# A change to a kernel

A Trainium2 kernel in raw Bass for eight cores. Each change is traced through the code before it is run; then its result is given, and at the end why.

## The inputs

From the reference program:

~~~python
D_MODEL = 1024
BATCH = 1
SEQ = 256
DEPTH = 1
GRID_W = 64
CTX_LEN = 256
HEAD_DIM = 64
D_MIX = D_MODEL
NA_HEADS = (D_MIX // 2) // HEAD_DIM
NA_WIDTH = NA_HEADS * HEAD_DIM
NA_WIN_R = 8
NA_WIN_C = 16
DIFF_QK = HEAD_DIM
DIFF_V = 2 * DIFF_QK
DIFF_HEADS = (D_MIX - NA_WIDTH) // DIFF_V
DIFF_WIDTH = DIFF_HEADS * DIFF_V
DIFF_QK_WIDTH = 2 * DIFF_HEADS * DIFF_QK
QKV_WIDTH = 3 * NA_WIDTH + 2 * DIFF_QK_WIDTH + DIFF_WIDTH
Q_BLOCK = 128
ROPE_THETA = 10000.0
PEER_HEADS = 8
PEER_NKEYS = 128
PEER_EXPERTS = PEER_NKEYS * PEER_NKEYS
PEER_QDIM = 256
PEER_TOPK = 16
TOKEN_BLOCK = 128
N_MOD = 6
EPS = 1e-6
kernel_name = "hybrid_natten_diffattn_peer_block"
_drawn_inputs = setup_inputs
def setup_inputs(seed: int = 0) -> dict:
    key = jax.random.key(seed)
    ks = jax.random.split(key, 16)
    nrm = lambda k, shape, s: s * jax.random.normal(k, shape, jnp.float32)
    return {
        "x": nrm(ks[0], (BATCH, SEQ, D_MODEL), 1.0),
        "c": nrm(ks[1], (BATCH, D_MODEL), 1.0),
        "ctx": nrm(ks[2], (BATCH, CTX_LEN, D_MODEL), 1.0),
        "c_ctx": nrm(ks[3], (D_MODEL,), 1.0),
        "w_ada": nrm(ks[4], (DEPTH, D_MODEL, N_MOD * D_MODEL), 0.5 * D_MODEL ** -0.5),
        "b_ada": nrm(ks[5], (DEPTH, N_MOD * D_MODEL), 0.02),
        "g_norm": 1.0 + nrm(ks[6], (DEPTH, 4, D_MODEL), 0.02),
        "w_in": nrm(ks[7], (DEPTH, D_MODEL, QKV_WIDTH), D_MODEL ** -0.5),
        "na_rel_bias": nrm(ks[8], (DEPTH, NA_HEADS, 2 * NA_WIN_R - 1, 2 * NA_WIN_C - 1), 0.1),
        "diff_lambda": nrm(ks[9], (DEPTH, 4, DIFF_QK), 0.1),
        "diff_subln": 1.0 + nrm(ks[10], (DEPTH, DIFF_V), 0.02),
        "w_out": nrm(ks[11], (DEPTH, D_MIX, D_MODEL), D_MIX ** -0.5),
        "peer_wq": nrm(ks[12], (DEPTH, D_MODEL, PEER_HEADS * PEER_QDIM), D_MODEL ** -0.5),
        "peer_keys": nrm(ks[13], (DEPTH, PEER_HEADS, 2, PEER_NKEYS, PEER_QDIM // 2), (PEER_QDIM // 2) ** -0.5),
        "peer_u": nrm(ks[14], (DEPTH, PEER_EXPERTS, D_MODEL), D_MODEL ** -0.5),
        "peer_v": nrm(ks[15], (DEPTH, PEER_EXPERTS, D_MODEL), D_MODEL ** -0.5),
    }
def setup_inputs(seed=0):
    import zlib
    import numpy as np
    out = dict(_drawn_inputs(seed))
    spreads = {}
    factors = {'na_rel_bias': 3.813, 'diff_lambda': 2.72}
    for name, (base, spread) in spreads.items():
        noise = np.random.default_rng([zlib.crc32(name.encode()), seed]).standard_normal(out[name].shape)
        drawn = base * np.exp(spread * noise) if base else spread * noise
        out[name] = __import__('jax').numpy.asarray(drawn.astype(out[name].dtype))
    for name, factor in factors.items():
        out[name] = (out[name] * factor).astype(out[name].dtype)
    return out
~~~

## The kernel

This version passes the check below. Parts that the changes do not touch are left out, as marked.

~~~python
import concourse.bass as bass
from concourse import mybir
from contextlib import ExitStack
NCORES = 8
D = 1024
T = 256
CTX = 256
LC = T + CTX
P = 128
NC = D // P
HD = 64
GRID_W = 64
WIN_C = 16
WIN_R = 8
ROWS = T // GRID_W
NA_HEADS = 8
DIFF_HEADS = 4
LAMBDA_INIT = 0.2
EPS = 1e-6
SCALE = HD ** -0.5
PH = 8
NK = 128
TOPK = 16
TOP8 = 8
NMOD = 6
MASKED = -1e30
REMOVED = -3.0e38
NQ = T // NCORES
QCOLS = GRID_W // NCORES
WCOLS = QCOLS + WIN_C
NWIN = ROWS * WCOLS
NKEYS = CTX + NWIN
NA_TILES = 3
TILES = LC // P
X_ORDER = [CTX // P] + [t for t in range(TILES) if t != CTX // P]
REP = P // NQ
ADA_N = 512
ADA_BLOCKS = NMOD * D // ADA_N
ADA_ORDER = [0, 2, 1, 3, 4, 5, 8, 9, 6, 7, 10, 11]
RING = 4
UNITS = 2 * NC
KRING = 4
GT1, SC2, SH2, GT2 = 4, 6, 8, 10
SLOTS = 2 * TOPK
GBUF = 15
HALVED = 2
WHOLE = SLOTS - HALVED
C_ID, C_HM, C_I16, C_G0, C_LN, C_BIN, C_ONE, C_ALL, C_LAM, C_END = (
    0, 128, 140, 156, 164, 165, 181, 182, 183, 187)
Q_COS, Q_SIN, Q_END = 0, P, 3 * P
R_COS, R_SIN, R_MASK, R_END = 0, 256, 512, 512 + NWIN
class Steps:
    def __init__(self, eng, sem):
        self.eng, self.sem, self.n = eng, sem, 0
    def add(self, ins):
        ins.then_inc(self.sem, 1)
        self.n += 1
    def wait(self):
        self.eng.wait_ge(self.sem, self.n)
    def link(self, ins):
        self.add(ins)
        self.wait()
def pieces():
    ada = [(f"ada{n}", P, 4 * ADA_N) for n in range(2 * ADA_BLOCKS)]
    keyed = [(f"wk{k}", P, 8 * P) for k in range(UNITS // 2)]
    x = [(f"x{t}", P, D) for t in X_ORDER]
    wqa, wo, wq = ([(f"{name}{k}", P, n * D) for k in range(of)]
                   for name, of, n in (("wqa", 2, 4), ("wo", 2, 4), ("wq", 4, 4)))
    gain = [(f"gain{k}", REP, D) for k in range(3)]
    return (x + [("cst", P, C_END + 2 * NC)] + ada[0:4] + keyed[0:1] + ada[4:6] + keyed[1:2] + ada[6:2 * GT1] + keyed[2:4]
            + [("rotq", NQ, Q_END), ("b", 8, ADA_N), gain[0], ("tab", HD // 2, R_MASK), ("mask", P, NWIN)] + wqa + keyed[4:]
            + ada[2 * GT1:2 * SC2] + [("bias", P, 2 * NWIN), wo[0]] + ada[2 * SC2:2 * SC2 + 2] + wq[1:2]
            + ada[2 * SC2 + 2:2 * SH2] + [gain[1], ("wv", P, NC * D), wo[1]] + ada[2 * SH2:2 * SH2 + 2] + wq[0:1]
            + ada[2 * SH2 + 2:2 * GT2] + wq[2:] + [("keys", P, 2 * PH * NK), gain[2]] + ada[2 * GT2:])
def program(nc, in_d, uv_d, out_d):
    f32, f32r, u32 = mybir.dt.float32, mybir.dt.float32r, mybir.dt.uint32
    ALU = mybir.AluOpType
    ACT = mybir.ActivationFunctionType
    AX = mybir.AxisListType.X
# ... lines 80 to 84 left out
    with whole:
        def on(name, shape, dt=f32, stack=whole):
            return stack.enter_context(nc.sbuf_tensor(name, shape, dt))
        def sem(name):
            return whole.enter_context(nc.semaphore(name))
# ... lines 90 to 104 left out
        PHT = place5[:, TILES * D:TILES * D + NC * 3 * P].rearrange("p (c n) -> p c n", c=NC)
# ... lines 106 to 108 left out
        rotq = on("rotq", [P, Q_END])
        rep = on("rep", [P, P])[:, :]
        tab = on("tab", [P, R_END])
        brow = on("brow", [8, ADA_N])
        bias = on("bias", [P, 2, P])
        cT = cst[:, C_END:].rearrange("p (c m) -> p c m", m=2)
        cS = on("cS", [P, NC, NQ])
# ... lines 116 to 119 left out
        stat = on("stat", [P, 32])
# ... lines 121 to 127 left out
        sh2 = on("sh2", [P, D])
        gg2 = on("gg2", [P, T])
        kT = on("kT", [P, 4, LC])
        yg, h2 = (kT[:, 2 * k:2 * k + 2, :].rearrange("p a n -> p (a n)") for k in range(2))
# ... lines 132 to 140 left out
        x1s = in_keys[:, 10 * P:12 * P]
        fo = attn
        qtmp = place2[:, 0:2 * T].rearrange("p (k n) -> p k n", k=2)
        Qz = place2[:, D:2 * D].rearrange("p (m b n) -> p m b n", m=4, b=2)
        E = place2[:, 2 * D:4 * D].rearrange("p (u n) -> p u n", u=4)
        PT = place2[:, 0:TILES * 3 * P].rearrange("p (a n) -> p a n", a=TILES)
# ... lines 147 to 160 left out
        expf = on("expf", [P, 2, TOPK])
        expert = on("expert", [P, SLOTS], u32)
        last_uvf, last_uv = abf[:, 0, 0:2 * HALVED + 1], ab[:, 0, 0:2 * HALVED + 1]
        gate = on("gate", [P, 2, TOPK])
        gsum = on("gsum", [P, 2])
        dots = on("dots", [P, SLOTS])
        gelu = on("gelu", [P, SLOTS])
        wS = bias[:, 0, :].rearrange("p (k t) -> p k t", k=4)
        PB = [whole.enter_context(nc.psum_tensor(f"PB{b}", [P, 512], f32)) for b in range(8)]
        xq_copied, tab_copied, rotq_loaded, rotq_copied, rotq_set, rep_ready = map(
# ... lines 171 to 180 left out
        wq_loaded = [sem(f"wq_loaded{k}") for k in range(4)]
        last_ready, v_gathered = sem("last_ready"), [sem(f"v_gathered{k}") for k in range(HALVED + 1)]
        sh2_rows_ready, sh2_ready, hN_copied = sem("sh2_rows_ready"), sem("sh2_ready"), [
            sem("hN_copied_even"), sem("hN_copied_odd")]
        gathered = [sem(f"gathered{k}") for k in range(GBUF)]
        dve_step, pool_step = sem("dve_step"), sem("pool_step")
        zeroed, gg1_zeroed, g2m_zeroed, pad_zeroed, silu_done, brow_ready = map(
# ... lines 188 to 206 left out
            sem, ["x1_ready", "x1sq_done", "x1var_ready", "x1rms_ready", "x1s_ready", "h2_ready", "h2T_done",
                  "h2T_copied"])
        pq_done, pq_copied, pqT_done, pqT_copied, s_done = map(
            sem, ["pq_done", "pq_copied", "pqT_done", "pqT_copied", "s_done"])
        expert_ready, best_ready, gexp_done, gate_ready = map(
            sem, ["expert_ready", "best_ready", "gexp_done", "gate_ready"])
        dot_done, gelu_done, w_ready, row_used = map(sem, ["dot_done", "gelu_done", "w_ready", "row_used"])
        fsq_done, fsum_done, eps_set, froot_done, out_ready, out_stored = map(
            sem, ["fsq_done", "fsum_done", "eps_set", "froot_done", "out_ready", "out_stored"])
        ident = cst[:, C_ID:C_ID + P]
        sel = rep[:, 0:2]
        lat = rep[:, 0:1].to_broadcast([P, P])
        heads_of = cst[:, C_HM:C_HM + 12].rearrange("p (k h) -> p k h", k=3)
        iota16 = cst[:, C_I16:C_I16 + TOPK]
        cosq = rotq[:, Q_COS:Q_SIN]
        sinq = rotq[:, Q_SIN:Q_END].rearrange("p (b n) -> p b n", b=2)
        SCORE_BANK = [5, 6, 7, 4]
        S_X, S_NMAX, S_RSUM, S_RINV, S_CF, S_ATT, S_Y, S_X1, S_F = 0, 4, 8, 12, 16, 17, 19, 24, 28
        def shift(c, m):
            j = 8 * (c // 4) + c % 4
            return modc[:, j:j + 1, m]
        def units_of(b):
            return 5 + b if b < 4 else 2 * b + 2
        def late_bank(b):
            return (3, 2) if b <= SC2 else (2, 3) if b == SH2 + 1 else (6, 7)
        block = whole.enter_context(nc.Block(no_gpsimd_drain=True))
        def gather_buffer(k):
            place, j = ((place13, k), (place2, k - 8), (place5, k - 12))[(k >= 8) + (k >= 12)]
            return place[:, j * 2 * D:(j + 1) * 2 * D]
        @block.sync
        def _(sp):
            def load_ada(first, last):
                for n in range(first, last):
                    if n >= RING:
                        sp.wait_ge(ada_used, n - RING + 1)
                    sp.dma_start(ada[:, n % RING, :, :].rearrange("p c n -> p (c n)"), at[f"ada{n}"]).then_inc(ada_loaded[n % RING], 16)
            for t in X_ORDER:
                sp.dma_start(xN[:, t, :], at[f"x{t}"]).then_inc(x_loaded[t], 16)
            sp.dma_start(cst[:, :], at["cst"]).then_inc(cst_loaded, 16)
            def load_wk(k):
                sp.dma_start(wk[:, 2 * k:2 * k + 2, :, :].rearrange("p u c n -> p (u c n)"),
                             at[f"wk{k}"]).then_inc(wk_loaded[k], 16)
            load_ada(0, 4)
            load_wk(0)
            load_ada(4, 6)
            load_wk(1)
            load_ada(6, 2 * GT1)
            load_wk(2)
            load_wk(3)
            sp.dma_start(rotq[0:NQ, :], at["rotq"]).then_inc(rotq_loaded, 16)
            sp.dma_start(brow[:, :], at["b"]).then_inc(brow_loaded, 16)
            sp.wait_ge(gg1_zeroed, 1)
            sp.dma_start(gg1[0:P:NQ, :], at["gain0"]).then_inc(g1_loaded, 16)
            sp.dma_start(tab[0:HD // 2, 0:R_MASK], at["tab"]).then_inc(tab_loaded, 16)
            sp.dma_start(tab[:, R_MASK:R_END], at["mask"]).then_inc(mask_loaded, 16)
            for k in range(2):
                sp.dma_start(wqa[:, 4 * k:4 * k + 4, :].rearrange("p c n -> p (c n)"), at[f"wqa{k}"]).then_inc(wqa_loaded[k], 16)
            for k in range(4, UNITS // 2):
                load_wk(k)
            load_ada(2 * GT1, 2 * SC2)
            sp.dma_start(bias[:, :, 0:NWIN], at["bias"].rearrange("p (a n) -> p a n", a=2)).then_inc(bias_loaded, 16)
            sp.wait_ge(k_units, units_of(3))
            sp.dma_start(wo[:, 0:4, :].rearrange("p c n -> p (c n)"), at["wo0"]).then_inc(wo_loaded[0], 16)
            load_ada(2 * SC2, 2 * SC2 + 2)
            def load_wq(k):
                sp.dma_start(wq[k // 2][:, 2 * (k % 2):2 * (k % 2) + 2, :].rearrange("p c n -> p (c n)"),
                             at[f"wq{k}"]).then_inc(wq_loaded[k], 16)
            sp.wait_ge(q_done, 1)
            load_wq(1)
            load_ada(2 * SC2 + 2, 2 * SH2)
            sp.wait_ge(k_units, UNITS)
            sp.wait_ge(g2m_zeroed, 1)
            sp.dma_start(g2m[0:P:NQ, :], at["gain1"]).then_inc(g2_loaded, 16)
            sp.dma_start(wv.rearrange("p c n -> p (c n)"), at["wv"]).then_inc(wv_loaded, 16)
            sp.dma_start(wo[:, 4:8, :].rearrange("p c n -> p (c n)"), at["wo1"]).then_inc(wo_loaded[1], 16)
            load_ada(2 * SH2, 2 * SH2 + 2)
            sp.wait_ge(ph_done, NC)
            load_wq(0)
            sp.wait_ge(att_done, 1)
            load_ada(2 * SH2 + 2, 2 * GT2)
            load_wq(2)
            load_wq(3)
            sp.dma_start(keys.rearrange("p r n -> p (r n)"), at["keys"]).then_inc(keys_loaded, 16)
            sp.wait_ge(h2_ready, 2)
            sp.dma_start(g2m[0:P:NQ, :], at["gain2"]).then_inc(g3_loaded, 16)
            load_ada(2 * GT2, 2 * ADA_BLOCKS)
            sp.wait_ge(out_ready, 1)
            sp.dma_start(out_d, fo[:, :]).then_inc(out_stored, 16)
            sp.wait_ge(out_stored, 16)
        @block.gpsimd
        def _(pool):
            own = Steps(pool, pool_step)
            def inverse_root(out, of, ready, done, count=1):
                pool.wait_ge(ready, count)
                nc.gpsimd.tensor_tensor(out, of, mhalf[:, 0:out.shape[1]], ALU.pow).then_inc(done, 1)
            nc.gpsimd.memset(cS[:, :, :], 0.0).then_inc(zeroed, 1)
            nc.gpsimd.memset(gg1[:, :], 0.0).then_inc(gg1_zeroed, 1)
            own.link(nc.gpsimd.memset(mhalf[:, :], -0.5))
            inverse_root(xrms[:, :], stat[:, S_X:S_X + TILES], xvar_ready, xrms_ready)
            for c in range(NC):
                pool.wait_ge(xT_copied, c + 1)
                pool.wait_ge(mod_ready, c // 4 + 1)
                nc.gpsimd.tensor_scalar(hT[:, c, 0:CTX], hT[:, c, 0:CTX], g1c[:, c, 1:2], shift(c, 1),
                                        ALU.mult, ALU.add).then_inc(hc_ready, 1)
            for m in range(2):
                pool.wait_ge(kmul_done, m + 1)
                nc.gpsimd.tensor_tensor(kT[:, 2 * m, CTX:], ktmp[:, 0, :], ktmp[:, 1, :], ALU.subtract)
                nc.gpsimd.tensor_tensor(kT[:, 2 * m + 1, CTX:], ktmp[:, 2, :], ktmp[:, 3, :],
                                        ALU.add).then_inc(k_roped, 1)
            pool.wait_ge(q_done, 1)
            nc.gpsimd.memset(E[:, 2:4, NKEYS:NA_TILES * P], 0.0).then_inc(pad_zeroed, 1)
            pool.wait_ge(bias_loaded, 16)
            pool.wait_ge(mask_loaded, 16)
            nc.gpsimd.tensor_tensor(bias[:, :, 0:NWIN], bias[:, :, 0:NWIN],
                                    tab[:, None, R_MASK:R_MASK + NWIN].to_broadcast([P, 2, NWIN]),
                                    ALU.add).then_inc(bias_ready, 1)
            pool.wait_ge(k_units, UNITS)
            nc.gpsimd.memset(g2m[:, :], 0.0).then_inc(g2m_zeroed, 1)
            inverse_root(arms[:, 0:1], stat[:, S_ATT + 1:S_ATT + 2], attvar_ready, attrms_ready)
            inverse_root(arms[:, 1:2], stat[:, S_Y + 3:S_Y + 4], yvar_ready, yrms_ready)
            inverse_root(arms[:, 2:3], stat[:, S_X1 + 3:S_X1 + 4], x1var_ready, x1rms_ready)
            def gather_part(s, at, first, parts, done):
                n = 2 * D // parts
                nc.gpsimd.indirect_dma_start(
                    out=gather_buffer(s % GBUF)[:, first:first + n], out_offset=None,
                    in_=uv_d.rearrange("e (k n) -> (e k) n", k=parts),
                    in_offset=bass.IndirectOffsetOnAxis(ap=last_uv[:, at:at + 1], axis=0)).then_inc(done, 16)
            for s in range(SLOTS):
                if s % TOP8 == 0:
                    pool.wait_ge(expert_ready, s // TOP8 + 1)
                if s == NC // 2:
                    pool.wait_ge(s_done, 2)
                if s >= GBUF:
                    pool.wait_ge(row_used, s - GBUF + 1)
                    pool.wait_ge(dot_done, s - GBUF + 1)
                if s < WHOLE:
                    nc.gpsimd.indirect_dma_start(
                        out=gather_buffer(s % GBUF), out_offset=None, in_=uv_d[:, :],
                        in_offset=bass.IndirectOffsetOnAxis(ap=expert[:, s:s + 1], axis=0)
                    ).then_inc(gathered[s % GBUF], 16)
                elif s == WHOLE:
                    pool.wait_ge(last_ready, 1)
                    gather_part(s, 0, 0, 2, gathered[s % GBUF])
                else:
                    gather_part(s, s - WHOLE, 0, 2, gathered[s % GBUF])
            for s in range(WHOLE, SLOTS - 1):
                gather_part(s, HALVED + s - WHOLE, D, 2, v_gathered[s - WHOLE])
            for k in range(2):
                gather_part(SLOTS - 1, 2 * HALVED - 1 + k, D + k * D // 2, 4, v_gathered[HALVED - 1 + k])
        @block.scalar
        def _(act):
            for t in X_ORDER:
                act.wait_ge(x_loaded[t], 16)
                nc.scalar.activation(hT[:, 2 * t:2 * t + 2, :].rearrange("p c t -> p (c t)"), xN[:, t, :],
                                     ACT.Square, accum_out=stat[:, S_X + t:S_X + t + 1]).then_inc(xsq_done, 1)
            act.wait_ge(cst_loaded, 16)
            act.wait_ge(zeroed, 1)
            nc.scalar.activation(cS[:, :, 0:2], cT[:, :, :], ACT.Silu).then_inc(silu_done, 1)
            for g in range(REP):
                ins = nc.scalar.copy(rep[NQ * g:NQ * (g + 1), :].rearrange("p (h n) -> p h n", h=REP),
                                     ident[0:NQ, None, 0:NQ].to_broadcast([NQ, REP, NQ]))
            ins.then_inc(rep_ready, 1)
            for c in range(NC):
                act.wait_ge(xT_done, c + 1)
                nc.scalar.copy(hT[:, c, :], PB[c % 4][:, :]).then_inc(xT_copied, 1)
            def key_weights_hi(first, last):
                for u in range(first, last):
                    act.wait_ge(wk_loaded[u // 2], 16)
                    if u >= KRING:
                        act.wait_ge(k_units, u - KRING + 1)
                    nc.scalar.copy(wk_hi[:, u % KRING, :, :], wk[:, u, :, :]).then_inc(wk_hi_ready, 1)
            def tokens_hi(first, last):
                for c in range(first, last):
                    act.wait_ge(hl_ready, c + 1)
                    act.wait_ge(hc_ready, c + 1)
                    nc.scalar.copy(h_hi[:, c, :], hT[:, c, :]).then_inc(h_hi_ready, 1)
# ... lines 383 to 400 left out
            def copy_kn(first, last):
                for b in range(first, last):
                    act.wait_ge(k_units, units_of(4 + b))
                    nc.scalar.copy(kTn[:, b, 0:NKEYS], PB[b % 2][:, 0:NKEYS]).then_inc(kn_copied, 1)
                    if b < 2:
                        key_weights_hi(12 + 2 * b, 14 + 2 * b)
            def copy_h(first, last):
                for t in range(first, last):
                    act.wait_ge(hN_done, 2 * t + 1)
                    nc.scalar.copy(hN[:, t, 0:512], PB[5][:, :]).then_inc(hN_copied[0], 1)
            def exps(u):
                n = LC if u < 2 else NKEYS
                act.wait_ge(max_ready, u + 1)
                nc.scalar.activation(E[:, u, 0:n], PB[SCORE_BANK[u]][:, 0:n], ACT.Exp,
                                     bias=stat[:, S_NMAX + u:S_NMAX + u + 1],
                                     accum_out=stat[:, S_RSUM + u:S_RSUM + u + 1]).then_inc(exp_done, 1)
            act.wait_ge(k_roped, 2)
            copy_kn(0, 2)
# ... lines 419 to 432 left out
            act.wait_ge(att_done, 1)
            nc.scalar.activation(PB[3][:, 0:P], PB[0][:, 0:P], ACT.Square, scale=stat[:, S_RINV:S_RINV + 1],
                                 accum_out=stat[:, S_ATT:S_ATT + 1]).then_inc(attsq_done, 1)
            act.wait_ge(yp_done, 1)
            nc.scalar.copy(ypS[:, 0:512], PB[2][:, :]).then_inc(yp_copied, 1)
            for k in range(2):
                act.wait_ge(y_done, k + 1)
                nc.scalar.activation(PB[k][:, :], PB[4 + k][:, :], ACT.Square,
                                     accum_out=stat[:, S_Y + k:S_Y + k + 1]).then_inc(ysq_done, 1)
            def shift_rows(k):
                act.wait_ge(ada_used, 2 * (SH2 + k) + 2)
                act.wait_ge(bc_done, SH2 + k - 1 - GT1)
                nc.scalar.copy(rows[:, k, :], PB[late_bank(SH2 + k)[0]][:, :]).then_inc(sh2_rows_ready, 1)
            def shift_columns(k):
                act.wait_ge(bc_done, SH2 + k - GT1 + 1)
                nc.scalar.copy(sh2[:, 512 * k:512 * (k + 1)], PB[late_bank(SH2 + k)[1]][:, :]).then_inc(sh2_ready, 1)
            shift_rows(0)
            for k in range(2):
                act.wait_ge(x1_ready, k + 1)
                nc.scalar.activation(PB[k][:, :], x1[:, 512 * k:512 * (k + 1)], ACT.Square,
                                     accum_out=stat[:, S_X1 + k:S_X1 + k + 1]).then_inc(x1sq_done, 1)
            shift_rows(1)
            shift_columns(0)
            shift_columns(1)
            act.wait_ge(h2T_done, 1)
            nc.scalar.copy(h2T, PB[0][:, 0:NC * NQ].rearrange("p (c t) -> p c t", c=NC)
                           ).then_inc(h2T_copied, 1)
            act.wait_ge(pq_done, 1)
            for e in range(2):
                nc.scalar.copy(qN[:, 2 * P * e:2 * P * (e + 1)], PB[1][:, 2 * P * e:2 * P * (e + 1)]
                               ).then_inc(pq_copied, 1)
            for e in range(2):
                act.wait_ge(pqT_done, e + 1)
                nc.scalar.copy(qTp[:, 2 * e:2 * e + 2, :], PB[2 + 2 * e][:, 0:2 * P].rearrange("p (j n) -> p j n", j=2)
                               ).then_inc(pqT_copied, 1)
            for g in range(REP):
                part = slice(NQ * g, NQ * (g + 1))
                ins = nc.scalar.copy(x1s[part, :], x1[part, T * g:T * (g + 1)])
            ins.then_inc(x1s_ready, 1)
            act.wait_ge(best_ready, 1)
            nc.scalar.activation(gate[:, :, :], gate[:, :, :], ACT.Exp).then_inc(gexp_done, 1)
            for s in range(SLOTS):
                act.wait_ge(dot_done, s + 1)
                nc.scalar.activation(gelu[:, s:s + 1], dots[:, s:s + 1], ACT.Gelu).then_inc(gelu_done, 1)
            nc.scalar.activation(lam[:, 2:3], mhalf[:, 0:1], ACT.Sqrt, scale=-2.0)
            act.wait_ge(row_used, SLOTS)
            nc.scalar.activation(PB[1][:, 0:T], PB[4][:, 0:T], ACT.Square,
                                 accum_out=stat[:, S_F:S_F + 1]).then_inc(fsq_done, 1)
            act.wait_ge(fsum_done, 1)
            act.wait_ge(eps_set, 1)
            nc.scalar.activation(stat[:, S_F + 1:S_F + 2], PB[0][:, 0:1], ACT.Sqrt, scale=1.0 / D,
                                 bias=stat[:, S_F + 2:S_F + 3]).then_inc(froot_done, 1)
        @block.vector
        def _(dve):
            own = Steps(dve, dve_step)
            v = nc.vector
            def mean_square(out, sums, n, ready):
                v.tensor_scalar(out, sums, 1.0 / n, EPS, ALU.mult, ALU.add).then_inc(ready, 1)
            v.memset(stat[:, S_F + 2:S_F + 3], EPS).then_inc(eps_set, 1)
            v.memset(rotq[2 * NQ:P, Q_COS:Q_SIN], SCALE)
            v.memset(rotq[2 * NQ:P, Q_SIN:Q_END], 0.0).then_inc(rotq_set, 1)
            dve.wait_ge(x_loaded[X_ORDER[0]], 16)
            for g in range(REP):
                ins = v.tensor_copy(xq[NQ * g:NQ * (g + 1), :], xN[0:NQ, X_ORDER[0], :])
            ins.then_inc(xq_copied, 1)
            dve.wait_ge(xsq_done, TILES)
            mean_square(stat[:, S_X:S_X + TILES], stat[:, S_X:S_X + TILES], D, xvar_ready)
            dve.wait_ge(xrms_ready, 1)
            for t in range(TILES):
                v.tensor_scalar(xN[:, t, :], xN[:, t, :], xrms[:, t:t + 1], None, ALU.mult).then_inc(xn_ready, 1)
            def ada_rows(b, bank):
                dve.wait_ge(ada_used, 2 * b + 2)
                if 2 <= b < GT1:
                    dve.wait_ge(modc_done, b - 1)
                elif b >= GT1 + 2:
                    dve.wait_ge(bc_done, b - 1 - GT1)
                if b >= GT1:
                    dve.wait_ge(g1_loaded if b < SC2 else g2_loaded if b < SH2 else g3_loaded, 16)
                    gain = (gg1 if b < SC2 else g2m)[:, 512 * (b % 2):512 * (b % 2 + 1)]
                    ins = v.tensor_tensor(rows[:, b % 2, :], PB[bank][:, :], gain, ALU.mult)
                else:
                    ins = v.tensor_copy(rows[:, b % 2, :], PB[bank][:, :])
                ins.then_inc(rows_ready, 1)
            def token_rest(c):
                dve.wait_ge(h_hi_ready, c + 1)
                v.tensor_tensor(h_lo[:, c, :], hT[:, c, :], h_hi[:, c, :].bitcast(f32), ALU.subtract
                                ).then_inc(h_lo_ready, 1)
            def key_weights_rest(first, last):
                for u in range(first, last):
                    dve.wait_ge(wk_hi_ready, u + 1)
                    v.tensor_tensor(wk_lo[:, u, :, :], wk[:, u, :, :], wk_hi[:, u % KRING, :, :].bitcast(f32),
                                    ALU.subtract).then_inc(wk_lo_ready, 1)
# ... lines 525 to 542 left out
            def tokens_rest(first, last):
                for c in range(first, last):
                    dve.wait_ge(hl_ready, c + 1)
                    dve.wait_ge(hc_ready, c + 1)
                    token_rest(c)
# ... lines 548 to 592 left out
            def maximum(u):
                dve.wait_ge(scored, u + 1)
                v.tensor_reduce(stat[:, S_NMAX + u:S_NMAX + u + 1], PB[SCORE_BANK[u]][:, 0:LC if u < 2 else NKEYS],
                                AX, ALU.max, negate=True).then_inc(max_ready, 1)
            ada_rows(GT1, late_bank(GT1)[0])
            key_weights_rest(12, 16)
# ... lines 599 to 609 left out
            def late(b):
                k = b - GT1
                cols = slice(512 * (k % 2), 512 * (k % 2 + 1))
                dve.wait_ge(bc_done, k + 1)
                src = PB[late_bank(b)[1]]
                if b < GT2:
                    dst = gg1 if b < SC2 else g2m
                    ins = v.tensor_copy(dst[:, cols], src[:, :])
                else:
                    for g in (2 * (k % 2), 2 * (k % 2) + 1):
                        part = slice(NQ * g, NQ * (g + 1))
                        ins = v.tensor_copy(gg2[part, :], src[part, T * (g % 2):T * (g % 2 + 1)])
                ins.then_inc(late_ready, 1)
            late(GT1)
            ada_rows(GT1 + 1, late_bank(GT1)[0])
            late(GT1 + 1)
            def copy_h(first, last):
                for t in range(first, last):
                    dve.wait_ge(hN_done, 2 * t + 2)
                    v.tensor_copy(hN[:, t, 512:], PB[6][:, :]).then_inc(hN_copied[1], 1)
# ... lines 630 to 687 left out
            def greatest(e, ranks, lists):
                for j in range(2):
                    own.add(v.max(m16[:, 2 * e + j, ranks], lists[j]))
                own.wait()
                for j in range(2):
                    own.add(v.max_index(i16[:, 2 * e + j, ranks], m16[:, 2 * e + j, ranks], lists[j]))
                own.wait()
                own.add(v.tensor_copy(ijf[:, 2 * e:2 * e + 2, ranks], i16[:, 2 * e:2 * e + 2, ranks]))
            def sums(e, out, n):
                own.link(v.tensor_tensor(out.rearrange("p (a b) -> p a b", b=n),
                                         m16[:, 2 * e, 0:n, None].to_broadcast([P, n, n]),
                                         m16[:, 2 * e + 1, None, 0:n].to_broadcast([P, n, n]), ALU.add))
# ... lines 700 to 731 left out
            v.tensor_tensor(gate[:, :, :], best[:, :, :], best[:, :, 0:1].to_broadcast([P, 2, TOPK]),
                            ALU.subtract).then_inc(best_ready, 1)
            dve.wait_ge(gexp_done, 1)
            own.link(v.tensor_reduce(gsum[:, :], gate[:, :, :], AX, ALU.add))
            own.link(v.reciprocal(gsum[:, :], gsum[:, :]))
            own.link(v.tensor_tensor(gate[:, :, :], gate[:, :, :], gsum[:, :, None].to_broadcast([P, 2, TOPK]),
                                     ALU.mult))
            gates = gate[:, :, :].rearrange("p e k -> p (e k)")
            last_experts = expf[:, 1, TOPK - HALVED:TOPK]
            own.add(v.tensor_scalar(last_uvf[:, 0:HALVED], last_experts, 2.0, None, ALU.mult))
            own.add(v.tensor_scalar(last_uvf[:, HALVED:2 * HALVED - 1], last_experts[:, 0:HALVED - 1], 2.0, 1.0,
                                    ALU.mult, ALU.add))
            for k in range(2):
                own.add(v.tensor_scalar(last_uvf[:, 2 * HALVED - 1 + k:2 * HALVED + k],
                                        last_experts[:, HALVED - 1:HALVED], 4.0, 2.0 + k, ALU.mult, ALU.add))
            own.wait()
            v.tensor_copy(last_uv, last_uvf).then_inc(last_ready, 1)
            def weigh(s):
                dve.wait_ge(gelu_done, s + 1)
                if s >= 4:
                    dve.wait_ge(row_used, s - 3)
                v.tensor_scalar(wS[:, s % 4, :], rep[:, 0:NQ], gelu[:, s:s + 1], gates[:, s:s + 1],
                                ALU.mult, ALU.mult).then_inc(w_ready, 1)
            for s in range(SLOTS):
                dve.wait_ge(gathered[s % GBUF], 16 * (s // GBUF + 1))
                if s:
                    dve.wait_ge(dot_done, s)
                v.tensor_tensor_reduce(products, gather_buffer(s % GBUF)[:, 0:D], h2, 1.0, 0.0, ALU.mult, ALU.add,
                                       accum_out=dots[:, s:s + 1]).then_inc(dot_done, 1)
                if s:
                    weigh(s - 1)
                if s == 2:
                    for b in (GT2, GT2 + 1):
                        ada_rows(b, late_bank(b)[0])
                        late(b)
            weigh(SLOTS - 1)
            dve.wait_ge(fsq_done, 1)
            dve.wait_ge(late_ready, 6)
            dve.wait_ge(x1s_ready, 1)
            own.add(v.tensor_tensor(fo[:, :], PB[4][:, 0:T], gg2[:, :], ALU.mult))
            dve.wait_ge(froot_done, 1)
            own.link(v.reciprocal(arms[:, 3:4], stat[:, S_F + 1:S_F + 2]))
            v.scalar_tensor_tensor(fo[:, :], fo[:, :], arms[:, 3:4], x1s[:, :], ALU.mult, ALU.add
                                   ).then_inc(out_ready, 1)
        @block.tensor
        def _(pe):
            mm = nc.tensor.matmul
            groups = [slice(NQ * g, NQ * (g + 1)) for g in range(REP)]
            pe.wait_ge(cst_loaded, 16)
            def ada_block(b, bank):
                for half in range(2):
                    n = 2 * b + half
                    pe.wait_ge(ada_loaded[n % RING], 16 * (n // RING + 1))
                    for g in range(4):
                        c = 4 * half + g
                        last = mm(PB[bank][groups[g], :], cS[:, c, :], ada[:, n % RING, g, :],
                                  start=(half == 0), stop=(half == 1))
                    last.then_inc(ada_used, 1)
                    if half == 0 and b >= GT1:
                        k = b - GT1
                        for g in range(REP):
                            part = slice(P * g, P * (g + 1))
                            mm(PB[bank][groups[g], part], ident[0:8, k:k + 1].to_broadcast([8, NQ]),
                               brow[:, part], start=False, stop=False)
            def mod_columns(b):
                pe.wait_ge(rows_ready, b + 1)
                if b == 0:
                    pe.wait_ge(rep_ready, 1)
                for e in range(4):
                    col = 2 * (4 * b + e)
                    last = mm(PB[6][:, col:col + 2], rows[:, b % 2, e * P:(e + 1) * P], sel, start=True, stop=True)
                last.then_inc(modc_done, 1)
            def late_columns(b):
                if SH2 <= b < GT2:
                    pe.wait_ge(sh2_rows_ready, b - SH2 + 1)
                else:
                    pe.wait_ge(rows_ready, b + 1 if b < SH2 else b - 1)
                if GT1 < b <= SH2:
                    pe.wait_ge(late_ready, b - GT1)
                elif b > GT2:
                    pe.wait_ge(late_ready, b - GT1 - 2)
                mm(PB[late_bank(b)[1]][:, :], lat, rows[:, b % 2, :], start=True, stop=True).then_inc(bc_done, 1)
            def late_block(b):
                ada_block(b, late_bank(b)[0])
                late_columns(b)
            def keys_unit(u):
                b, half = (u % 4, u // 4) if u < 8 else (u // 2, u % 2)
                bank = b if b < 4 else b % 2
                if u == 0:
                    pe.wait_ge(xT_copied, NC)
                elif b >= 4 and half == 0:
                    if b < 6:
                        pe.wait_ge(kmul_done, 1)
                    else:
                        pe.wait_ge(kn_copied, b - 5)
                n = LC if b < 4 else NKEYS
                pe.wait_ge(wk_hi_ready, u + 1)
                pe.wait_ge(wk_lo_ready, u + 1)
                for e in range(4):
                    c = 4 * half + e
                    if b == 0:
                        pe.wait_ge(h_hi_ready, c + 1)
                        pe.wait_ge(h_lo_ready, c + 1)
                    mm(PB[bank][:, 0:n], wk_hi[:, u % KRING, e, :], h_hi[:, c, 0:n], start=(c == 0), stop=False)
                    mm(PB[bank][:, 0:n], wk_hi[:, u % KRING, e, :], h_lo[:, c, 0:n], start=False, stop=False)
                    last = mm(PB[bank][:, 0:n], wk_lo[:, u, e, :], h_hi[:, c, 0:n], start=False,
                              stop=(c == NC - 1))
                last.then_inc(k_units, 1)
            def keys_block(b):
                keys_unit(2 * b)
                keys_unit(2 * b + 1)
            def turn_x(first, last_c):
                for c in range(first, last_c):
                    if c >= 4:
                        pe.wait_ge(xT_copied, c - 3)
                    for t in range(TILES):
                        last = nc.tensor.transpose(PB[c % 4][:, t * P:(t + 1) * P], xN[:, t, c * P:(c + 1) * P],
                                                   ident)
                    last.then_inc(xT_done, 1)
# ... lines 851 to 867 left out
            pe.wait_ge(lam_ready, 1)
            mm(PB[7][:, 0:2], cst[:, C_ALL:C_ALL + 1].to_broadcast([P, P]), lam[:, 2:4], start=True, stop=True
               ).then_inc(lam_dot, 1)
            for u in range(4, 8):
                keys_unit(u)
            def turn_h(first, last_n):
                for n in range(first, last_n):
                    if n >= 2:
                        pe.wait_ge(hN_copied[n % 2], n // 2)
                    t = n // 2
                    for e in range(4):
                        last = nc.tensor.transpose(PB[5 + n % 2][:, e * P:(e + 1) * P],
                                                   hT[:, 4 * (n % 2) + e, t * P:(t + 1) * P], ident)
                    last.then_inc(hN_done, 1)
            def scores(u):
                n = LC if u < 2 else NKEYS
                out = PB[SCORE_BANK[u]]
                for b in range(2):
                    src = kT[:, 2 * u + b, :] if u < 2 else kTn[:, 2 * (u - 2) + b, :]
                    last = mm(out[:, 0:n], Qz[:, u, b, :], src[:, 0:n], start=(b == 0), stop=(b == 1 and u < 2))
                if u >= 2:
                    last = mm(out[:, CTX:NKEYS], ident, bias[:, u - 2, 0:NWIN], start=False, stop=True)
                last.then_inc(scored, 1)
            own_tokens = slice(CTX, CTX + NQ)
            for c in range(NC):
                pe.wait_ge(wqa_loaded[c // 4], 16)
                for g in range(REP):
                    last = mm(PB[4][groups[g], 0:T], hT[:, c, own_tokens], wqa[:, c, T * g:T * (g + 1)],
                              start=(c == 0), stop=(c == NC - 1))
            last.then_inc(q_done, 1)
# ... lines 898 to 925 left out
            def turn_probs(k, source, tiles):
                for t in range(tiles):
                    last = nc.tensor.transpose(PB[k][:, t * P:(t + 1) * P], E[:, source, t * P:(t + 1) * P], ident)
                last.then_inc(pT_done, 1)
# ... lines 930 to 941 left out
            for c in range(NC):
# ... lines 943 to 945 left out
                for t in (0, 3, 1, 2):
                    n = 3 * P if t < 3 else P
                    last = mm(out[:, 0:n], hN[:, t, c * P:(c + 1) * P], PT[:, t, 0:n], start=(t == 0), stop=(t == 2))
                last.then_inc(ph_done, 1)
                if c == 1:
# ... lines 951 to 953 left out
            for c in range(NC):
                pe.wait_ge(ph_copied[c % 2], c // 2 + 1)
                for bank, n, heads, at in ((0, P, 0, 0), (1, HD, P, 4 * P), (2, HD, 2 * P, 4 * P + HD)):
                    for g in range(REP):
                        last = mm(PB[bank][groups[g], 0:n], PHT[:, c, heads + NQ * g:heads + NQ * (g + 1)],
                                  wv[:, c, at + P * g:at + P * g + n], start=(c == 0), stop=(c == NC - 1))
            last.then_inc(att_done, 1)
# ... lines 961 to 968 left out
            for half in range(2):
                for k in range(2):
                    for g in range(REP):
                        last = mm(PB[2 + half][groups[g], :], attT[:, k, NQ * g:NQ * (g + 1)],
                                  wo[:, 4 * k + g, 512 * half:512 * (half + 1)], start=(k == 0), stop=(k == 1))
            last.then_inc(yp_done, 1)
            late_columns(SC2 + 1)
            pe.wait_ge(yp_copied, 2)
            for half in range(2):
                mm(PB[4 + half][:, :], rep, ypS[:, 512 * half:512 * (half + 1)], start=True, stop=True
                   ).then_inc(y_done, 1)
            for b in (SH2, SH2 + 1):
# ... lines 981 to 986 left out
                                           ident[0:NQ, 0:NQ])
            last.then_inc(h2T_done, 1)
            pe.wait_ge(h2T_copied, 1)
            for c in range(NC):
                pe.wait_ge(wq_loaded[c // 2], 16)
                for g in range(REP):
                    last = mm(PB[1][groups[g], :], h2T[:, c, :], wq[c // 4][:, c % 4, 512 * g:512 * (g + 1)],
                              start=(c == 0), stop=(c == NC - 1))
            last.then_inc(pq_done, 1)
            for e in range(2):
                pe.wait_ge(pq_copied, e + 1)
                for j in range(2):
                    at = (2 * e + j) * P
                    last = nc.tensor.transpose(PB[2 + 2 * e][:, j * P:(j + 1) * P], qN[:, at:at + P], ident)
                last.then_inc(pqT_done, 1)
            pe.wait_ge(keys_loaded, 16)
            for e in range(2):
                pe.wait_ge(pqT_copied, e + 1)
                for j in range(2):
                    for g in range(REP):
                        last = mm(PB[3 + 2 * e][groups[g], j * NK:(j + 1) * NK],
                                  qTp[:, 2 * e + j, NQ * g:NQ * (g + 1)], keys[:, 4 * g + 2 * e + j, :],
                                  start=True, stop=True)
                last.then_inc(s_done, 1)
            for s in range(SLOTS):
                pe.wait_ge(gathered[s % GBUF], 16 * (s // GBUF + 1))
                if s >= WHOLE:
                    pe.wait_ge(v_gathered[s - WHOLE], 16)
                pe.wait_ge(w_ready, s + 1)
                for g in range(REP):
                    if s == SLOTS - 1 and g == REP // 2:
                        pe.wait_ge(v_gathered[HALVED], 16)
                    last = mm(PB[4][groups[g], 0:T], wS[:, s % 4, :],
                              gather_buffer(s % GBUF)[:, D + T * g:D + T * (g + 1)],
                              start=(s == 0), stop=(s == SLOTS - 1))
                last.then_inc(row_used, 1)
                if s == 0:
                    for b in (GT2, GT2 + 1):
                        late_block(b)
            pe.wait_ge(fsq_done, 1)
            mm(PB[0][:, 0:1], rep, stat[:, S_F:S_F + 1], start=True, stop=True).then_inc(fsum_done, 1)
def core_tokens(core):
    import numpy as np
    t = np.arange(T)
    col = t % GRID_W
    mine = (col // QCOLS) == core
    base = min(max(QCOLS * core - WIN_C // 2, 0), GRID_W - WCOLS)
    window = (col >= base) & (col < base + WCOLS) & ~mine
    return t[mine], np.concatenate([t[mine], t[window], t[~mine & ~window]])
def constants(core):
    import numpy as np
    cst = np.zeros((P, C_END), np.float32)
    p = np.arange(P)
    cst[:, C_ID:C_ID + P] = np.eye(P)
    for h in range(4):
        cst[:, C_HM + h] = p // 32 == h
        cst[:, C_HM + 4 + h] = p // HD == h
        cst[:, C_HM + 8 + h] = 2 + p // HD == h
    cst[SC2 - GT1:SH2 - GT1, C_ONE] = 1.0
    cst[:, C_ALL] = 1.0
    cst[:, C_I16:C_I16 + TOPK] = np.arange(TOPK)
    mine, order = core_tokens(core)
    freq = np.float32(10000.0) ** (-np.arange(HD // 4, dtype=np.float32) / (HD // 4))
    def angles(t):
        row, col = (t // GRID_W).astype(np.float32), (t % GRID_W).astype(np.float32)
        return np.concatenate([row[:, None] * freq, col[:, None] * freq], axis=-1)
    aq = np.tile(angles(mine), (1, DIFF_HEADS))
    rotq = SCALE * np.concatenate([np.cos(aq), -np.sin(aq), np.sin(aq)], axis=1)
    ak = angles(order).T
    tab = np.concatenate([np.cos(ak), np.sin(ak)], axis=1)
    qc = mine[p % NQ] % GRID_W
    start = np.clip(qc - WIN_C // 2, 0, GRID_W - WIN_C)[:, None]
    kc = (order[:NWIN] % GRID_W)[None, :]
    mask = np.where((kc >= start) & (kc < start + WIN_C), 0.0, MASKED).astype(np.float32)
    return cst, rotq.astype(np.float32), tab, mask
def kernel(**inputs):
    import numpy as np
    import concourse.bacc as bacc
    from concourse.bass_utils import run_bass_kernel_spmd
    a = {k: np.asarray(x) for k, x in inputs.items()}
    def chunks(w):
        return w.reshape(-1, P, w.shape[1]).transpose(1, 0, 2)
    w_in = a["w_in"][0]
    qa, ka, va, qd, kd, vd = (w_in[:, 512 * k:512 * (k + 1)] for k in range(6))
    def halves(w):
        return w.reshape(D, 2, DIFF_HEADS, HD // 2, 2).transpose(0, 1, 4, 2, 3).reshape(D, 512)
    wk = np.concatenate([halves(kd), ka], axis=1).reshape(2, 4, P, 2, 4, P)
    wk = np.stack([wk[:, :, :, 0].transpose(0, 3, 2, 1, 4), wk[:, :, :, 1].transpose(3, 0, 2, 1, 4)
                   .reshape(2, 4, P, 4, P)]).reshape(UNITS // 2, 2, P, 4 * P).transpose(0, 2, 1, 3).reshape(UNITS // 2, P, -1)
    wqa = chunks(np.concatenate([halves(qd), qa], axis=1))
    pair = va.reshape(D, 2, 4, HD).transpose(0, 2, 1, 3).reshape(D, 512)
    wv = chunks(np.concatenate([vd, pair], axis=1))
    w_out = a["w_out"][0]
    wo = chunks(np.concatenate([w_out[512:], w_out[:512].reshape(2, 4, HD, D).transpose(1, 0, 2, 3).reshape(512, D)]))
    wq = chunks(a["peer_wq"][0]).reshape(P, 2, 4, -1).transpose(1, 0, 2, 3)
    ada = a["w_ada"][0].reshape(2, 4, P, ADA_BLOCKS, ADA_N).transpose(3, 0, 2, 1, 4)[ADA_ORDER].reshape(
        2 * ADA_BLOCKS, P, 4, ADA_N)
    b_ada = a["b_ada"][0]
    g_norm = a["g_norm"][0]
    keys = a["peer_keys"][0].reshape(2 * PH, NK, P).transpose(2, 0, 1)
    uv = np.concatenate([a["peer_u"][0], a["peer_v"][0]], axis=1)
    gain = np.repeat(g_norm[1:4, None, :], REP, axis=1)
    shared = {"b": b_ada.reshape(ADA_BLOCKS, ADA_N)[ADA_ORDER[GT1:]], "wv": wv, "keys": keys}
    shared |= {f"gain{k}": gain[k] for k in range(3)}
    shared |= {f"ada{n}": ada[n] for n in range(2 * ADA_BLOCKS)}
    shared |= {f"wk{k}": wk[k] for k in range(UNITS // 2)}
    shared |= {f"{name}{k}": w[:, 4 * k:4 * k + 4] for name, w in (("wqa", wqa), ("wo", wo)) for k in range(2)}
    shared |= {f"wq{k}": wq[k // 2][:, 2 * (k % 2):2 * (k % 2) + 2] for k in range(4)}
    uv = np.ascontiguousarray(uv)
    x, ctx = a["x"][0], a["ctx"][0]
    cond = np.stack([a["c"][0], a["c_ctx"]]).T.reshape(NC, P, 2).transpose(1, 0, 2).reshape(P, 2 * NC)
    maps = []
    for core in range(NCORES):
        mine, order = core_tokens(core)
        cst, rotq, tab, mask = constants(core)
        cst[:, C_G0:C_G0 + NC] = g_norm[0].reshape(NC, P).T
        cst[:HD, C_LAM:C_END] = a["diff_lambda"][0].T
        cst[:, C_LN] = a["diff_subln"][0]
        cst[:, C_BIN:C_BIN + 2 * NC] = b_ada[:2 * D].reshape(2, 2, 4, P).transpose(3, 1, 0, 2).reshape(P, 2 * NC)
        keyed = order[:NWIN]
        r_off = keyed[None, :] // GRID_W - mine[:, None] // GRID_W + WIN_R - 1
        c_off = np.clip(keyed[None, :] % GRID_W - mine[:, None] % GRID_W + WIN_C - 1, 0, 2 * WIN_C - 2)
        bias = a["na_rel_bias"][0][:, r_off, c_off].reshape(2, P, NWIN).transpose(1, 0, 2)
        local = {
            "cst": np.concatenate([cst, cond], axis=1),
            "rotq": rotq,
            "tab": tab,
            "mask": mask,
            "bias": bias,
        }
        tiles = np.concatenate([ctx, x[order]]).reshape(TILES, P, D)
        local |= {f"x{t}": tiles[t] for t in range(TILES)} | shared
        whole = np.concatenate([np.asarray(local[name], np.float32).reshape(-1) for name, _, _ in pieces()])
        maps.append({"in_all": whole, "in_uv": uv})
    nc = bacc.Bacc("TRN2", target_bir_lowering=False, num_devices=1)
    args = [nc.dram_tensor(k, v.shape, mybir.dt.float32, kind="ExternalInput").ap() for k, v in maps[0].items()]
    out = nc.dram_tensor("out_dram", (P, T), mybir.dt.float32, kind="ExternalOutput").ap()
# ... lines 1124 to 1126 left out
    for core in range(NCORES):
        mine, _ = core_tokens(core)
        part = np.asarray(got.results[core]["out_dram"]).reshape(REP, NQ, T)
        result[0, mine] = part.transpose(1, 0, 2).reshape(NQ, D)
    return result
~~~

## The check

Each version is built for the chip and then run in the instruction-level simulator with its race detector on. The run must end, and the outputs must be finite and agree with the reference within bounds. A version can fail by a data race, a semaphore race, a deadlock, NaN or inf, wrong values, a read of memory that it has not written, or a refusal by the build. The simulator fills memory that was never written with NaN and refuses most reads of bytes that still belong to an earlier tile.

## Change 1, to the kernel above

~~~diff
--- before.py
+++ after.py
@@ -233,6 +233,8 @@
         def gather_buffer(k):
             place, j = ((place13, k), (place2, k - 8), (place5, k - 12))[(k >= 8) + (k >= 12)]
             return place[:, j * 2 * D:(j + 1) * 2 * D]
+        def rows_v(k):
+            return gather_buffer(k)[:, D:2 * D].rearrange("p (h g n) -> p g h n", h=2, g=REP)
         @block.sync
         def _(sp):
             def load_ada(first, last):
@@ -475,20 +477,21 @@
                 act.wait_ge(dot_done, s + 1)
                 nc.scalar.activation(gelu[:, s:s + 1], dots[:, s:s + 1], ACT.Gelu).then_inc(gelu_done, 1)
             nc.scalar.activation(lam[:, 2:3], mhalf[:, 0:1], ACT.Sqrt, scale=-2.0)
-            act.wait_ge(row_used, SLOTS)
-            nc.scalar.activation(PB[1][:, 0:T], PB[4][:, 0:T], ACT.Square,
-                                 accum_out=stat[:, S_F:S_F + 1]).then_inc(fsq_done, 1)
+            for h in range(2):
+                act.wait_ge(row_used, SLOTS + h)
+                nc.scalar.activation(PB[1][:, P * h:P * (h + 1)], PB[4][:, P * h:P * (h + 1)], ACT.Square,
+                                     accum_out=stat[:, S_F + 2 * h:S_F + 2 * h + 1]).then_inc(fsq_done, 1)
             act.wait_ge(fsum_done, 1)
             act.wait_ge(eps_set, 1)
             nc.scalar.activation(stat[:, S_F + 1:S_F + 2], PB[0][:, 0:1], ACT.Sqrt, scale=1.0 / D,
-                                 bias=stat[:, S_F + 2:S_F + 3]).then_inc(froot_done, 1)
+                                 bias=stat[:, S_F + 3:S_F + 4]).then_inc(froot_done, 1)
         @block.vector
         def _(dve):
             own = Steps(dve, dve_step)
             v = nc.vector
             def mean_square(out, sums, n, ready):
                 v.tensor_scalar(out, sums, 1.0 / n, EPS, ALU.mult, ALU.add).then_inc(ready, 1)
-            v.memset(stat[:, S_F + 2:S_F + 3], EPS).then_inc(eps_set, 1)
+            v.memset(stat[:, S_F + 3:S_F + 4], EPS).then_inc(eps_set, 1)
             v.memset(rotq[2 * NQ:P, Q_COS:Q_SIN], SCALE)
             v.memset(rotq[2 * NQ:P, Q_SIN:Q_END], 0.0).then_inc(rotq_set, 1)
             dve.wait_ge(x_loaded[X_ORDER[0]], 16)
@@ -758,17 +761,20 @@
                     dve.wait_ge(dot_done, s)
                 v.tensor_tensor_reduce(products, gather_buffer(s % GBUF)[:, 0:D], h2, 1.0, 0.0, ALU.mult, ALU.add,
                                        accum_out=dots[:, s:s + 1]).then_inc(dot_done, 1)
-                if s:
+                if 0 < s < WHOLE:
                     weigh(s - 1)
+                if s >= WHOLE - 1:
+                    weigh(s)
                 if s == 2:
                     for b in (GT2, GT2 + 1):
                         ada_rows(b, late_bank(b)[0])
                         late(b)
-            weigh(SLOTS - 1)
-            dve.wait_ge(fsq_done, 1)
             dve.wait_ge(late_ready, 6)
             dve.wait_ge(x1s_ready, 1)
-            own.add(v.tensor_tensor(fo[:, :], PB[4][:, 0:T], gg2[:, :], ALU.mult))
+            for h in range(2):
+                dve.wait_ge(fsq_done, h + 1)
+                own.add(v.tensor_tensor(fo[:, P * h:P * (h + 1)], PB[4][:, P * h:P * (h + 1)],
+                                        gg2[:, P * h:P * (h + 1)], ALU.mult))
             dve.wait_ge(froot_done, 1)
             own.link(v.reciprocal(arms[:, 3:4], stat[:, S_F + 1:S_F + 2]))
             v.scalar_tensor_tensor(fo[:, :], fo[:, :], arms[:, 3:4], x1s[:, :], ALU.mult, ALU.add
@@ -1013,18 +1019,26 @@
                 if s >= WHOLE:
                     pe.wait_ge(v_gathered[s - WHOLE], 16)
                 pe.wait_ge(w_ready, s + 1)
-                for g in range(REP):
-                    if s == SLOTS - 1 and g == REP // 2:
-                        pe.wait_ge(v_gathered[HALVED], 16)
-                    last = mm(PB[4][groups[g], 0:T], wS[:, s % 4, :],
-                              gather_buffer(s % GBUF)[:, D + T * g:D + T * (g + 1)],
-                              start=(s == 0), stop=(s == SLOTS - 1))
-                last.then_inc(row_used, 1)
+                if s < SLOTS - 1:
+                    for g in range(REP):
+                        last = mm(PB[4][groups[g], 0:T].rearrange("p (h n) -> p h n", h=2), wS[:, s % 4, :],
+                                  rows_v(s % GBUF)[:, g, :, :], start=(s == 0), stop=False)
+                    last.then_inc(row_used, 1)
+                else:
+                    for h in range(2):
+                        if h:
+                            pe.wait_ge(v_gathered[HALVED], 16)
+                        for g in range(REP):
+                            last = mm(PB[4][groups[g], P * h:P * (h + 1)], wS[:, s % 4, :],
+                                      rows_v(s % GBUF)[:, g, h, :], start=False, stop=True)
+                        last.then_inc(row_used, 1)
                 if s == 0:
                     for b in (GT2, GT2 + 1):
                         late_block(b)
-            pe.wait_ge(fsq_done, 1)
-            mm(PB[0][:, 0:1], rep, stat[:, S_F:S_F + 1], start=True, stop=True).then_inc(fsum_done, 1)
+            for h in range(2):
+                pe.wait_ge(fsq_done, h + 1)
+                last = mm(PB[0][:, 0:1], rep, stat[:, S_F + 2 * h:S_F + 2 * h + 1], start=(h == 0), stop=(h == 1))
+            last.then_inc(fsum_done, 1)
 def core_tokens(core):
     import numpy as np
     t = np.arange(T)
@@ -1084,7 +1098,8 @@
     b_ada = a["b_ada"][0]
     g_norm = a["g_norm"][0]
     keys = a["peer_keys"][0].reshape(2 * PH, NK, P).transpose(2, 0, 1)
-    uv = np.concatenate([a["peer_u"][0], a["peer_v"][0]], axis=1)
+    peer_v = a["peer_v"][0].reshape(-1, REP, 2, P).transpose(0, 2, 1, 3).reshape(-1, D)
+    uv = np.concatenate([a["peer_u"][0], peer_v], axis=1)
     gain = np.repeat(g_norm[1:4, None, :], REP, axis=1)
     shared = {"b": b_ada.reshape(ADA_BLOCKS, ADA_N)[ADA_ORDER[GT1:]], "wv": wv, "keys": keys}
     shared |= {f"gain{k}": gain[k] for k in range(3)}
~~~

### Trace

1. The hunks, in order.
   - `rows_v(k)`: a new view of the second half of a gather buffer, `[P, g, h, n]` with h=2, g=4, n=128.
   - Scalar tail: two Squares, of `PB[4]` columns 0:128 and 128:256, into `PB[1]`. They wait for `row_used` 32 and 33, put sums in `stat` columns 28 and 30, and increment `fsq_done` twice. The Sqrt bias moves to `stat` column 31.
   - Vector start: the `EPS` memset moves from column 30 to 31.
   - Vector loop and tail: `weigh` is called at other trips, and the `gg2` product is split into two halves behind `fsq_done` 1 and 2.
   - Tensor loop: rows 0 to 30 use a two-run output. Row 31 is split into two column halves with a `row_used` increment each. The `rep` sum becomes two accumulating matmuls in `PB[0]`.
   - Host: the `peer_v` columns are reordered.

2. Host order against the view. `reshape(-1, REP, 2, P).transpose(0, 2, 1, 3)` takes original column 256g + 128h + n to 512h + 128g + n. `rows_v` splits `D:2*D` as `(h g n)`, so `[:, g, h, n]` is original column 256g + 128h + n. The output `PB[4][groups[g], 0:T]`, viewed as `(h n)`, puts it at 128h + n of group g, the old place. `gg2`, `x1s` and the host's final reshape keep their layout, so the values agree.

3. Does the last row's quarter gather match the halves? `gather_part(SLOTS - 1, ..., D + k * D // 2, 4, v_gathered[HALVED - 1 + k])` has n = 512 and index 4e + 2 + k, from `last_uvf` scaled by 4.0 with 2.0 + k. For k=0 that is V columns 0:512, which is h=0 for all four g; k=1 is h=1. Row 31 first waits for `v_gathered[31 - 30]`, which is k=0, and before h=1 for `v_gathered[HALVED]`, which is k=1. Row 30 waits for `v_gathered[0]`, its whole V half. Every V byte is therefore waited for before its read.

4. Weigh calls by hand. Trip 0 calls none. Trip 1 calls `weigh(0)`, trip 2 `weigh(1)`, trip 15 `weigh(14)`. Trip 29 (`WHOLE - 1`) calls `weigh(28)` and then `weigh(29)`; trips 30 and 31 call `weigh(30)` and `weigh(31)`. All 32 are called once, in order.
   Could the earlier calls deadlock? `weigh(31)` needs `gelu_done` 32, which needs `dot_done` 32, issued just before it. It also needs `row_used` 28, that is rows 0 to 27, whose weights and whole gathers precede. `weigh(30)` needs `row_used` 27. `wS` slot 31 % 4 = 3 was last read by row 27, covered by 28. The loop has no cycle.

5. The `row_used` count. Rows 0 to 30 give 31, row 31 h=0 gives 32 and h=1 gives 33. The scalar waits for `SLOTS + h`, so 32 and 33 match. The pool's largest wait is 31 - 15 + 1 = 17. One engine makes all the increments, and the Trainium skill (TensorE) says matmuls finish in program order, so no wait is met by the wrong increment.

6. `stat` columns. S_F is 28: sums in 28 and 30, root in 29, `EPS` in 31, and `stat` is `[P, 32]`. The memset increments `eps_set`, which the scalar waits for before the Sqrt. `S_X1 + 3` is 27, so that does not overlap. Columns 28 and 30 are read by the PE only behind `fsq_done` 1 and 2.

7. Accumulation flags. Row 0 uses `start=True` on each of the four 32-partition groups over all 256 columns. Later rows accumulate in those columns, and row 31 ends each half with `start=False, stop=True`. The `PB[0]` pair starts at h=0 and stops at h=1 in the same column. `fsum_done` rises after the second, and the scalar waits for it before reading `PB[0]`. While the h=0 matmul writes `PB[0]`, the second Square writes `PB[1]`, another bank. The `PB[0]` pair is in order.

8. Now bank 4 in the tail. `PB` tensors are `[P, 512]` float32, 2 KiB per partition, so both halves of `PB[4]` are in one bank. After `row_used` 32 the scalar runs
   `nc.scalar.activation(PB[1][:, P * h:...], PB[4][:, P * h:...], ACT.Square, ...)` with h=0, on all 128 partitions.
   The PE has meanwhile gone on to `pe.wait_ge(v_gathered[HALVED], 16)` and then `mm(PB[4][groups[g], P * h:P * (h + 1)], ...)` with h=1, on the same four quadrants.
   Does anything order that Square with these matmuls? The PE's waits before h=1 are `w_ready` 32 and `v_gathered[HALVED]`. Neither depends on `fsq_done`, whose first wait on the PE comes after the loop. In the other direction the first Square needs 32 only, not 33. The two are unordered.

9. Is it harmless because the columns differ? The Trainium skill (PSUM) says two different engines on one bank and quadrant at once raise a collision, a TensorE write against a ScalarE read included, and that disjoint columns still collide. The bytes do not overlap, but the bank is shared. The old code had the scalar wait for all 32 rows, so no PE write to bank 4 remained then.

10. The vector's half. After `fsq_done` 1 it runs `tensor_tensor(fo[:, 0:128], PB[4][:, 0:128], gg2[...])`. The PE may still be writing h=1, and the scalar's second Square, behind `row_used` 33 only, reads `PB[4][:, 128:256]`. Neither is ordered with this vector read. The same skill page counts read against read as a collision too. The old `dve.wait_ge(fsq_done, 1)` came after the only Square, so it kept those two apart. The h=1 product waits for `fsq_done` 2 and is safe.

11. The remaining vector tail. Both `fo` products are added to `own`, and `own.link` on the reciprocal waits for them before the `scalar_tensor_tensor` reads `fo`. `late_ready` 6 and `x1s_ready` still precede. Each product takes only one input from PSUM, and the new 3-D moving operand has contiguous runs of 128 float32. In the vector tail no other fault arises.

12. Weighing. Values, counts, reads and slots hold. Bank 4 is entered by the PE (row 31, h=1), the scalar (first Square) and the vector (first product) with no semaphore between them, in two places. The first met is the scalar read against the PE write; the vector read against the scalar read follows. Whether they meet in the same cycles depends on when the last quarter lands, but no wait excludes it. The forecast is a PSUM bank conflict, reported as a data race.

Verdict before the run: it fails with a data race (chance of passing: 14 in 100).

### Result

The version failed with a data race.

~~~text
PsumBankConflict: PSUM bank conflict (core 0): Activation READ(PB4) and the earlier PE WRITE(PB4) both use PSUM bank 4, partitions 0-31, and nothing orders them: the earlier instruction is PE instruction #800 and engine Activation is only synchronized with PE instructions through #799.
Prior Instruction I-2233 :  PE Matmult wait:S[v_gathered2]>=16 out=[dt.float32@PB4_set+128:[[512, 32], [1, 128]]] in=[dt.float32@place13_set+3584:[[16384, 128], [1, 128]], dt.float32@bias_set+96:[[256, 128], [1, 32]]] start_tensor_calc=False stop_tensor_calc=True tile_size=(128, 32) tile_position=(0, 0) 
Current Instruction I-593 : ACT Activation wait:S[row_used]>=32 out=[dt.float32@PB1_set:[[512, 128], [1, 128]], dt.float32@stat_set+28:[[32, 128], [1, 1]]] in=[dt.float32@PB4_set:[[512, 128], [1, 128]], 0, 1, 0] func=ActivationFunctionType.Square  update:S[fsq_done]++1
~~~

## Trying a fix

Step 8 of the trace found it: PE instruction #800, the row 31 h=1 matmul at PB4+128, shares bank 4 with the Square behind row_used 32. Step 10's vector read is the same slip. A repair must give each half its own bank; another wait would serialize them.

~~~diff
--- before.py
+++ after.py
@@ -222,4 +222,5 @@
         sinq = rotq[:, Q_SIN:Q_END].rearrange("p (b n) -> p b n", b=2)
         SCORE_BANK = [5, 6, 7, 4]
+        HALF_BANK = [4, 2]
         S_X, S_NMAX, S_RSUM, S_RINV, S_CF, S_ATT, S_Y, S_X1, S_F = 0, 4, 8, 12, 16, 17, 19, 24, 28
         def shift(c, m):
@@ -480,5 +481,5 @@
             for h in range(2):
                 act.wait_ge(row_used, SLOTS + h)
-                nc.scalar.activation(PB[1][:, P * h:P * (h + 1)], PB[4][:, P * h:P * (h + 1)], ACT.Square,
+                nc.scalar.activation(PB[1][:, P * h:P * (h + 1)], PB[HALF_BANK[h]][:, P * h:P * (h + 1)], ACT.Square,
                                      accum_out=stat[:, S_F + 2 * h:S_F + 2 * h + 1]).then_inc(fsq_done, 1)
             act.wait_ge(fsum_done, 1)
@@ -774,5 +775,5 @@
             for h in range(2):
                 dve.wait_ge(fsq_done, h + 1)
-                own.add(v.tensor_tensor(fo[:, P * h:P * (h + 1)], PB[4][:, P * h:P * (h + 1)],
+                own.add(v.tensor_tensor(fo[:, P * h:P * (h + 1)], PB[HALF_BANK[h]][:, P * h:P * (h + 1)],
                                         gg2[:, P * h:P * (h + 1)], ALU.mult))
             dve.wait_ge(froot_done, 1)
@@ -1022,6 +1023,7 @@
                 if s < SLOTS - 1:
                     for g in range(REP):
-                        last = mm(PB[4][groups[g], 0:T].rearrange("p (h n) -> p h n", h=2), wS[:, s % 4, :],
-                                  rows_v(s % GBUF)[:, g, :, :], start=(s == 0), stop=False)
+                        for h in range(2):
+                            last = mm(PB[HALF_BANK[h]][groups[g], P * h:P * (h + 1)], wS[:, s % 4, :],
+                                      rows_v(s % GBUF)[:, g, h, :], start=(s == 0), stop=False)
                     last.then_inc(row_used, 1)
                 else:
@@ -1030,5 +1032,5 @@
                             pe.wait_ge(v_gathered[HALVED], 16)
                         for g in range(REP):
-                            last = mm(PB[4][groups[g], P * h:P * (h + 1)], wS[:, s % 4, :],
+                            last = mm(PB[HALF_BANK[h]][groups[g], P * h:P * (h + 1)], wS[:, s % 4, :],
                                       rows_v(s % GBUF)[:, g, h, :], start=False, stop=True)
                         last.then_inc(row_used, 1)
~~~

Half 0 stays in bank 4 and half 1 accumulates in bank 2, so the early Square and first product share no bank with the last matmuls, nor the first product with the second Square. Bank 2's printed last reader, the first qTp copy, is behind pqT_copied before row 0. Row 0 starts each bank and group once, and row_used still reaches 33. The remaining risk is a left-out use of bank 2, such as the definition of products, which is unlikely. Chance of passing: 88 in 100.

The patched version passed the check.

The pass confirms that halves in banks 4 and 2 remove the conflict, step 10's two pairs included; it was not run on a chip. The patch cures the fault and keeps the early Square and product. It gives up the two-run output: rows 0 to 30 take eight matmuls each, not four. "A repair must give each half its own bank" is too strong, since later waits would also cure the bank conflict: the first Square behind `row_used` 33 and the first product behind `fsq_done` 2. Whether a left-out line uses bank 2, such as the definition of `products`, cannot be read from the printed code; the passing run found no conflict there.

## Why change 1 failed

The rule that decides the case is in the Trainium skill's PSUM page: two engines on one bank and quadrant must be kept apart in time, disjoint columns included. Before the change `act.wait_ge(row_used, SLOTS)` followed the last write to bank 4, and `dve.wait_ge(fsq_done, 1)` followed the only Square. A chip would be harmed if the accesses overlap in time: the same page measured collisions with wrong read data and status 1004.

The trace in hindsight. The forecast was right. Step 8 decided it, with step 9 supplying the bank rule. Step 12 undercounts: it speaks of two places, but the code leaves three pairs unordered, since step 10's vector read against the PE's h=1 write is a third. Step 8's list of PE waits is incomplete: it leaves out `gathered[s % GBUF]` and `v_gathered[s - WHOLE]`; neither depends on `fsq_done`, so its conclusion holds.

Recounted: `row_used` reaches 31 + 2 = 33, the pool's largest wait is 17, `weigh` is called 32 times, and sums sit in `stat` columns 28 and 30. The patched version keeps the rescheduled `weigh` calls, the host order, the quarter gather's pairing with the halves, the `stat` columns and the `PB[0]` pair, and it passes, which bears out steps 2 to 6 and the `PB[0]` part of step 7. The two-run output, and the single start over all 256 columns of bank 4 in step 7, are gone from it, so its passing run does not show them.

Step 10's two pairs, the vector's first product against the PE's h=1 write and against the second Square, were not reported; the code supports both, and the patched version lacks them, since the first product reads bank 4 while the h=1 write and the second Square use bank 2.

To carry over. When a final accumulation is split into column halves so that readers start early, check whether both halves share a PSUM bank in the same quadrants: if they do, each reader must be ordered against the other half's writes and the other engine's reads, whatever the columns, or the halves must be accumulated in different banks from the first row on.
